# A change to a kernel

A Trainium2 kernel in raw Bass. Each change is traced through the code before it is run; then its result is given, and at the end why.

## The inputs

From the reference program:

~~~python
D_MODEL = 1024
BATCH = 1
SEQ = 1024
DEPTH = 1
DEC_BATCH = 8
DEC_SEQ = 1
PAST_LEN = 256
PAGE_SIZE = 128
SSM_INNER = 2 * D_MODEL
SSM_HEAD_DIM = 64
SSM_HEADS = SSM_INNER // SSM_HEAD_DIM
SSM_GROUPS = 4
SSM_STATE = 128
SSM_CONV = 4
SSM_CHUNK = 128
SSM_GN = SSM_GROUPS * SSM_STATE
SSM_CONV_DIM = SSM_INNER + 2 * SSM_GN
ATTN_HEAD_DIM = 64
ATTN_HEADS = D_MODEL // ATTN_HEAD_DIM
ATTN_KV_HEADS = 4
ATTN_WIDTH = ATTN_HEADS * ATTN_HEAD_DIM
IDX_HEADS = 4
IDX_DIM = 64
IDX_WEIGHT_SCALE = IDX_HEADS ** -0.5 * IDX_DIM ** -0.5
TOPK_MAX = 256
Q_BLOCK = 128
ROPE_THETA = 10000.0
FFN_HIDDEN = ((8 * D_MODEL + 3 * 256 - 1) // (3 * 256)) * 256
NORM_EPS = 1e-6
IN_SPLITS = (SSM_INNER, SSM_INNER, SSM_GN, SSM_GN, SSM_HEADS,
             ATTN_WIDTH, ATTN_KV_HEADS * ATTN_HEAD_DIM, ATTN_KV_HEADS * ATTN_HEAD_DIM,
             IDX_HEADS * IDX_DIM, IDX_DIM, IDX_HEADS, D_MODEL, D_MODEL)
IN_DIM = sum(IN_SPLITS)
kernel_name = 'ssd_dsa_gated_hybrid_step'
~~~

The reference program's inputs, by name, type and shape:

~~~text
x_prompt: float32 [1, 1024, 1024]
x_sample: float32 [8, 1, 1024]
cache_k: float32 [1, 20, 128, 4, 64]
cache_v: float32 [1, 20, 128, 4, 64]
cache_kidx: float32 [1, 20, 128, 64]
state_conv: float32 [1, 8, 3, 3072]
state_ssm: float32 [1, 8, 32, 64, 128]
page_table: int32 [8, 2]
c_prompt: float32 [1, 1024]
c_sample: float32 [8, 1024]
w_ada: float32 [1, 1024, 6144]
b_ada: float32 [1, 6144]
norm1_g: float32 [1, 1024]
w_in: float32 [1, 1024, 9060]
conv_w: float32 [1, 4, 3072]
conv_b: float32 [1, 3072]
dt_bias: float32 [1, 32]
a_log: float32 [1, 32]
d_skip: float32 [1, 32]
ssm_norm_g: float32 [1, 2048]
w_proj_ssm: float32 [1, 2048, 1024]
w_proj_attn: float32 [1, 1024, 1024]
w_out: float32 [1, 1024, 1024]
norm2_g: float32 [1, 1024]
w_ffn_in: float32 [1, 1024, 5632]
w_ffn_out: float32 [1, 2816, 1024]
final_g: float32 [1024]
~~~

## The kernel

This version passes the check below. Parts that the changes do not touch are left out, as marked.

~~~python
from contextlib import ExitStack
import concourse.bass as bass
from concourse import mybir
F32 = mybir.dt.float32
F32R = mybir.dt.float32r
I32 = mybir.dt.int32
BF16 = mybir.dt.bfloat16
ALU = mybir.AluOpType
ACT = mybir.ActivationFunctionType
AX = mybir.AxisListType
P = 128
D = 1024
SEQ, DEC = 1024, 8
NT = SEQ + DEC
TT = SEQ // P
KB = D // P
TC, CW = 3, NT // 3
EPS = 1e-6
INNER, HEADS, HD, GROUPS, NST, CONV = 2048, 32, 64, 4, 128, 4
# ... lines 20 to 22 left out
AH, KVH = 16, 4
# ... lines 24 to 27 left out
TOPK = min(256, SEQ // 4)
STOPK = min(256, SKEYS // 4)
FFN = 2816
FB = FFN // P
# ... lines 32 to 34 left out
ATT_SCALE = HD ** -0.5
# ... lines 36 to 40 left out
def rows_of(t):
    return P if t < TT else DEC
class Chip:
    pass
def weight_slabs(A):
# ... lines 46 to 54 left out
    for i in range(ADA_FIRST):
        add("ada", (k8(0), cols(A["w_ada"], 256 * i, 256)))
# ... lines 57 to 65 left out
            add("gates", (k8(0), cols(A["w_ada"], 256 * (ADA_FIRST + 2 * i + j), 256)))
    for g in range(GROUPS):
        n = f"g{g}" if g else "gates"
        for i in range(2):
            add(n, (k8(0), cols(A["w_in"], C_X + GW * g + 256 * i, 256)))
        add(n, (k8(0, P), cols(A["w_in"], C_B + P * g, P)), (k8(P, P), cols(A["w_in"], C_C + P * g, P)))
        n = f"g{g}"
        for i in range(2):
            add(n, (k8(0), cols(A["w_in"], C_Z + GW * g + 256 * i, 256)))
    return slabs, span
def ring_landed(K, n):
    return K.landed[n % RING], 16 * sum(len(K.slabs[m]) for m in range(n % RING, n + 1, RING))
def ring_load(K, eng, stage, used):
    first, last = K.span[stage]
    for n in range(first + RING, min(last + RING, len(K.slabs))):
        eng.wait_ge(*used(n - RING - first))
        for place, src in K.slabs[n]:
# ... lines 83 to 91 stand in the diff
        c_rows = sb("c_rows", [9, D])
        c_silu = sb("c_silu", [9, D])
# ... lines 94 to 106 stand in the diff
            sp.dma_start(c_rows[1:9, :], A["c_sample"]).then_inc(c_in, 16)
            sp.dma_start(K.ident[:], A["k_ident"]).then_inc(K.ident_in, 16)
            for n in range(RING):
                for place, src in K.slabs[n]:
                    sp.dma_start(place(K.ring[:, n, :]), src).then_inc(K.landed[n], 16)
            sp.dma_start(mod[:, :], A["b_ada"][0, 0:2 * D].partition_broadcast(9)).then_inc(mod_b, 16)
            rows = ((0, 0, A["conv_w"][0].rearrange("i (b p) -> (i b) p", p=P), 96),
                    (0, 96, A["conv_b"][0].rearrange("(b p) -> b p", p=P), 24),
                    (1, 0, A["norm1_g"][0].rearrange("(b p) -> b p", p=P), 8),
                    (1, 8, A["norm2_g"][0].rearrange("(b p) -> b p", p=P), 8),
                    (1, 16, A["ssm_norm_g"][0].rearrange("(b p) -> b p", p=P), 16))
            for part, r0, src, n in rows:
                sp.dma_start(vec_rows[r0:r0 + n, part, :], src).then_inc(vec_in, 16)
            for dst, name in ((K.le, "k_le"), (K.gt, "k_gt"), (K.ones, "k_ones"), (K.diag_off, "k_diag_off")):
                sp.dma_start(dst[:], A[name]).then_inc(K.const_in, 16)
            for i, name in enumerate(("dt_bias", "a_log", "d_skip")):
# ... lines 123 to 260 stand in the diff
    n_slabs = last - first
    SMALL, QI, KK, V, Q0 = 0, 1, 2, 3, 4
    with ExitStack() as ctx:
        def sb(name, shape):
            return ctx.enter_context(nc.sbuf_tensor(name, shape, F32))
        stg = sb("stg", [P, 2, 9, 256])
        rot = sb("rot", [P, 2, 9, 256])
        tmp = sb("tmp", [P, 2, 256])
        gemm, out_of_ps = K.sem("qkv_in_psum"), K.sem("qkv_rows")
        t_a, t_b, rotated = K.sem("rope_cos_part"), K.sem("rope_sin_part"), K.sem("roped_tiles")
        dtT_ps, kept = K.sem("dtT_in_psum"), K.sem("sample_rows_kept")
        turned, moved = K.sem("qk_turned"), K.sem("qk_moved")
        ki_stored, k_stored, v_stored = (K.store_sem(n) for n in ("ki_stored", "k_stored", "v_stored"))
        block = ctx.enter_context(nc.Block())
        rope_cols = [(32, 1), (0, 4), (0, 4), None] + [(0, 4)] * 4
        roped_before = [9 * sum(1 for c in rope_cols[:s] if c) for s in range(n_slabs + 1)]
        def turns(s):
# ... lines 278 to 287 left out
            return [(lambda t, j=j: r[:, t, P * j:P * j + P], P,
                     [(full, T.qiT[:, j, :] if s == QI else T.qT[:, 2 * (s - Q0) + j, 0:SEQ])]) for j in range(2)]
        units = [(s, src, w, dst, h) for s in range(n_slabs) for src, w, dst in turns(s) for h in range(2)]
        units_before = [sum(1 for u in units if u[0] < s) for s in range(n_slabs + 1)]
        @block.sync
        def _(sp):
            for dst, name in ((K.cos, "k_cos"), (K.sin, "k_sin")):
                sp.dma_start(dst[:], A[name]).then_inc(K.const_in, 16)
            ring_load(K, sp, "qkv", lambda i: (gemm, 9 * i + 9) if i else (dtT_ps, 1))
        @block.gpsimd
        def _(pool):
            pool.wait_ge(rotated, roped_before[SMALL + 1])
            r = rot[:, SMALL % 2]
            pool.dma_start(A["kidx_prompt"][0, 0].rearrange("(t p) d -> p t d", p=P), r[:, 0:TT, 32:96]).then_inc(ki_stored, 16)
            pool.dma_start(A["kidx_sample"][0, :, 0], r[0:DEC, TT, 32:96]).then_inc(ki_stored, 16)
            pool.wait_ge(rotated, roped_before[KK + 1])
            r = rot[:, KK % 2]
            pool.dma_start(A["k_prompt"][0, 0].rearrange("(t p) g d -> p t (g d)", p=P), r[:, 0:TT, :]).then_inc(k_stored, 16)
            pool.dma_start(A["k_sample"][0, :, 0].rearrange("b g d -> b (g d)"), r[0:DEC, TT, :]).then_inc(k_stored, 16)
            pool.wait_ge(out_of_ps, 9 * (V + 1))
            pool.dma_start(A["v_prompt"][0, 0].rearrange("(t p) g d -> p t (g d)", p=P), T.v[:, 0:TT, :]).then_inc(v_stored, 16)
            pool.dma_start(A["v_sample"][0, :, 0].rearrange("b g d -> b (g d)"), T.v[0:DEC, TT, :]).then_inc(v_stored, 16)
            for done in (ki_stored, k_stored, v_stored):
                pool.wait_ge(done, 32)
        @block.scalar
        def _(act):
            def rows(s):
                for t in range(9):
                    r, n = rows_of(t), 100 if s == SMALL else 256
# ... lines 317 to 319 left out
                    dst = T.v[0:r, t, :] if s == V else stg[0:r, s % 2, t, 0:n]
                    nc.scalar.copy(dst, ps[0:r, (9 * s + t) % 4, 0:n]).then_inc(out_of_ps, 1)
            def turn_moves(s):
                for u in range(units_before[s], units_before[s + 1]):
                    _, _, _, places, h = units[u]
                    act.wait_ge(turned, u + 1)
                    for rows, dst in places:
                        mv = nc.scalar.copy(dst[:, 512 * h:512 * h + 512], ps[rows, 4 + u % 3, :])
                    mv.then_inc(moved, 1)
# ... lines 329 to 334 left out
        def _(dve):
            m = 0
            dve.wait_ge(K.const_in, 16 * 12)
            for s in range(n_slabs):
# ... lines 339 to 346 left out
                if s >= 2:
                    dve.wait_ge(turned, units_before[s - 1])
# ... lines 349 to 381 left out
        def _(pe):
            def gemm_slab(s):
# ... lines 384 to 386 left out
                pe.wait_ge(*ring_landed(K, n))
# ... lines 388 to 395 left out
            def turn_slab(s):
                for u in range(units_before[s], units_before[s + 1]):
                    _, src, w, _, h = units[u]
                    if u >= 3:
                        pe.wait_ge(moved, u - 2)
# ... lines 401 to 404 left out
                    mm.then_inc(turned, 1)
# ... lines 406 to 415 left out
BIAS_AT = [P * i * (i + 1) // 2 for i in range(TT + 1)]
def select(K, hT, T):
    nc, A, ps = K.nc, K.A, K.ps
    first, last = K.span["gates"]
    with ExitStack() as ctx:
        def sb(name, shape):
            return ctx.enter_context(nc.sbuf_tensor(name, shape, F32))
# ... lines 423 to 432 left out
        step = K.sem("select_step")
        score_step, score_done, picked = K.sem("score_step"), K.sem("score_done"), K.sem("keys_picked")
        mod_sum, mod_kept, mod_out = K.sem("mod_sums"), K.sem("mod_kept"), [K.store_sem(f"mod_stored{i}") for i in range(2)]
        block = ctx.enter_context(nc.Block())
# ... lines 437 to 453 left out
        def _(sp):
            def used(i):
                if i >= 24:
                    return xbc_sum, 2 * TC * (i - 23)
                return (mod_sum, 2 * (i // 3) + i % 3) if i % 3 else (gemm, 2 * TC * (i // 3 + 1))
            ring_load(K, sp, "gates", used)
        @block.gpsimd
        def _(pool):
# ... lines 462 to 466 left out
            for i in range(2, TT):
                L = P * (i + 1)
                sc = score[:, i % 2, 0:L]
# ... lines 470 to 479 left out
                v.tensor_tensor(sc[:, L - P:L], sc[:, L - P:L], K.diag_off[:], ALU.add).then_inc(score_done, 1)
        @block.tensor
        def _(pe):
            for kind, u in order:
# ... lines 484 to 494 left out
                else:
# ... lines 496 to 498 left out
                    if kind == "mod":
                        n = first + 3 * (u // 2) + 1 + u % 2
                        pe.wait_ge(*ring_landed(K, n))
# ... lines 502 to 506 left out
                    if kind == "xbc":
                        f, c = u // TC, u % TC
                        if u % (2 * TC) == 0:
                            pe.wait_ge(*ring_landed(K, first + 24 + f // 2))
# ... lines 511 to 525 left out
        def _(act):
            for kind, u in order:
                if kind == "index":
                    i, h = units[u]
                    L = P * (i + 1)
# ... lines 531 to 566 left out
        def _(dve):
# ... lines 568 to 576 left out
            for i in range(2, TT):
                L = P * (i + 1)
                sc, wk, e, cu = score[:, i % 2, 0:L], work[:, 0:L], eq[:, 0:L], cum[:, 0:L]
# ... lines 580 to 596 left out
def attend(K, T):
    nc, A, ps = K.nc, K.A, K.ps
    with ExitStack() as ctx:
        def sb(name, shape):
            return ctx.enter_context(nc.sbuf_tensor(name, shape, F32))
# ... lines 602 to 609 left out
        total, inv = sb("total", [P, 2, AH]), sb("inv", [P, 2, AH])
# ... lines 611 to 616 left out
        block = ctx.enter_context(nc.Block())
# ... lines 618 to 620 left out
        def chunks(i):
            L = P * (i + 1)
# ... lines 623 to 627 left out
        def _(sp):
            sp.dma_start(own_head[:], A["k_head"][0:AH, 0:D]).then_inc(head_in, 16)
# ... lines 630 to 662 left out
                events.append(("inv", tile(n) - 1, n))
# ... lines 664 to 666 left out
        for e, (kind, q, _) in enumerate(events):
# ... lines 668 to 673 left out
        def _(pe):
# ... lines 675 to 688 left out
            def turn(n):
                i = tile(n)
                pe.wait_ge(probs, n + 1)
                for q in range(turn_groups(n), turn_groups(n) + (1 if i < 4 else 2)):
                    e = seen["prob", q]
                    bank_free(pe, e)
                    b0 = 4 * (q - turn_groups(n))
                    for b in range(b0, min(b0 + 4, i + 1)):
                        mm = nc.tensor.transpose(ps[:, 4 + e % 3, P * (b - b0):P * (b - b0) + P],
                                                 prob[:, n % 2, P * b:P * b + P], K.ident[:])
                    mm.then_inc(t_ps, 1)
# ... lines 700 to 742 left out
        def _(dve):
            def logit(n):
                i = tile(n)
                L = P * (i + 1)
# ... lines 747 to 749 left out
                nc.vector.tensor_tensor_reduce(
                    out=prob[:, n % 2, 0:L], in0=ps[:, 2 * (n % 2):2 * (n % 2) + 2, :].rearrange("p a n -> p (a n)")[:, chunks(i)[0]:chunks(i)[0] + L],
                    in1=T.bias[:, BIAS_AT[i]:BIAS_AT[i] + L], scale=1.0, scalar=FAR, op0=ALU.add, op1=ALU.max,
                    accum_out=top[:, n % 2:n % 2 + 1]).then_inc(logits, 1)
# ... lines 754 to 767 left out
            def scale(i):
# ... lines 769 to 788 left out
        def _(act):
            e = 0
            def move(upto):
# ... lines 792 to 808 left out
            def exp(n):
                i, h = tile(n), n % AH
                L = P * (i + 1)
# ... lines 812 to 814 left out
                nc.scalar.activation(prob[:, n % 2, 0:L], prob[:, n % 2, 0:L], ACT.Exp, bias=nbias[:, n % 2:n % 2 + 1],
                                     scale=ATT_SCALE, accum_out=total[:, i % 2, h:h + 1]).then_inc(probs, 1)
# ... lines 817 to 821 left out
def attend_samples(K, T):
    nc, A, ps = K.nc, K.A, K.ps
    KP = 2
    with ExitStack() as ctx:
        def sb(name, shape, dt=F32):
            return ctx.enter_context(nc.sbuf_tensor(name, shape, dt))
# ... lines 828 to 841 left out
        stat = sb("sstat", [P, 4])
        table_in, who_in = K.sem("page_table_in"), K.sem("who_in")
        i_in, k_in, v_in = K.sem("index_pages_in"), K.sem("key_pages_in"), K.sem("value_pages_in")
        step = K.sem("sample_step")
# ... lines 846 to 851 left out
        block = ctx.enter_context(nc.Block())
# ... lines 853 to 1014 left out
def steps(K, S):
    nc, A, ps = K.nc, K.A, K.ps
    NC = TT * HEADS
    W = NC + DEC
    with ExitStack() as ctx:
        def sb(name, shape):
            return ctx.enter_context(nc.sbuf_tensor(name, shape, F32))
# ... lines 1022 to 1026 left out
        mod = sb("mod3", [9, 4 * D])
# ... lines 1028 to 1030 left out
        mod_in, modT_ps, modT_step = K.sem("mod3_in"), K.sem("modT_in_psum"), K.sem("modT_step")
        gate_ps, gate_done, gate_out = K.sem("gate_in_psum"), K.sem("gate_done"), K.sem("gate_stored")
        head_in, step = K.sem("head_in"), K.sem("dt_step")
# ... lines 1034 to 1036 left out
        block = ctx.enter_context(nc.Block())
        @block.sync
        def _(sp):
            sp.dma_start(head_x[:], A["k_head"]).then_inc(head_in, 16)
            sp.dma_start(mod[:], A["s_mod"]).then_inc(mod_in, 16)
            sp.dma_start(mod_bias[:], A["b_ada"][0, 2 * D:6 * D].partition_broadcast(9)).then_inc(mod_in, 16)
            sp.wait_ge(gate_done, 4)
            for b in range(4):
                r = P if b % 2 == 0 else DEC
                sp.dma_start(A["s_gates"][b, 0:r, :], gate_sb[0:r, b, :]).then_inc(gate_out, 16)
            sp.wait_ge(gate_out, 64)
# ... lines 1048 to 1064 left out
        def _(pool):
            pool.wait_ge(mod_in, 32)
            for c0, n in ((D, 2 * D), (0, D), (3 * D, D)):
                cols = slice(c0, c0 + n)
                nc.gpsimd.tensor_tensor(mod[:, cols], mod[:, cols], mod_bias[:, cols], ALU.add).then_inc(mod_done, 1)
# ... lines 1070 to 1147 left out
def ssm(K, hT, S):
    nc, A, ps = K.nc, K.A, K.ps
    first = K.span["g0"][0] - 3
    FBS = 6
    PW = CONV - 1 + NT
    with ExitStack() as ctx:
        def sb(name, shape):
            return ctx.enter_context(nc.sbuf_tensor(name, shape, F32))
# ... lines 1156 to 1177 left out
        stat = sb("ssm_stat", [P, 4, 2])
# ... lines 1179 to 1200 left out
        block = ctx.enter_context(nc.Block())
        here = [3, 3, 2, 2, 2, 2, 2, 2]
        before = [sum(here[:c]) for c in range(TT + 1)]
# ... lines 1204 to 1387 left out
            def turn(g, c):
                n = TT * g + c
                pe.wait_ge(ynormed, n + 1)
                pe.wait_ge(cb_done, 2 * min(n + 3, TT * (g + 1)))
                if c == TT - 1:
                    pe.wait_ge(yT_done, n)
                for j in range(4):
                    t = tr(ps[:, 0, P * j:P * j + P], y[:, c % 2, P * j:P * j + P], K.ident[:])
                t.then_inc(yT_ps, 1)
# ... lines 1397 to 1577 left out
        def _(dve):
# ... lines 1579 to 1607 left out
            for g in range(GROUPS):
# ... lines 1609 to 1724 left out
                def scale(c):
# ... lines 1726 to 1761 left out
class SplitRing:
    def __init__(self, K, ctx, kept):
# ... lines 1764 to 1766 left out
        self.raw = ctx.enter_context(nc.sbuf_tensor("w_raw", [P, 2, SLAB], F32))
# ... lines 1768 to 1771 left out
    def load(self, eng, n):
# ... lines 1773 to 1777 left out
        for at, src in parts:
            dst = self.raw[:, n % 2, :].rearrange("p (k n) -> p k n", n=256 if nk == KB else 512)
            w = src.shape[2]
            eng.dma_start(dst[:, 0:nk, at:at + w], src).then_inc(self.landed[n % 2], 16)
    def load_stage(self, eng, stage):
        first, last = self.span[stage]
# ... lines 1784 to 1796 left out
    def split_stage(self, pool, stage, used):
        first, last = self.span[stage]
# ... lines 1799 to 1807 left out
        mm = nc.tensor.matmul(out, al, bh, start=False, stop=(i == len(terms) - 1))
    return mm
def merge(K, W, merged):
    nc, A, ps = K.nc, K.A, K.ps
    first = W.span["merge"][0]
    PU = KB * TC
    NU = 3 * PU
    with ExitStack() as ctx:
        def sb(name, shape, dt=F32):
            return ctx.enter_context(nc.sbuf_tensor(name, shape, dt))
# ... lines 1818 to 1820 left out
        part = sb("m_part", [P, 2, CW])
# ... lines 1822 to 1824 left out
        block = ctx.enter_context(nc.Block())
# ... lines 1826 to 1828 left out
        def _(sp):
            for n in range(3):
                W.load(sp, n)
            W.load_stage(sp, "merge")
        @block.gpsimd
        def _(pool):
            W.split_slab(pool, first)
            W.split_stage(pool, "merge", lambda i: (gemm, 2 * TC * (i + 1)))
        @block.scalar
        def _(act):
            def load(q):
# ... lines 1840 to 1843 left out
                src = A["s_ssm"][KB * s:KB * s + KB] if s < 2 else A["s_att"]
# ... lines 1845 to 1915 left out
def project_out(K, W, merged, source):
    nc, A, ps = K.nc, K.A, K.ps
    first = W.span["out"][0]
    with ExitStack() as ctx:
        def sb(name, shape, dt=F32):
            return ctx.enter_context(nc.sbuf_tensor(name, shape, dt))
# ... lines 1922 to 1924 left out
        part = sb("o_part", [P, 2, 256])
        x_in, gate_in, gemm = K.sem("o_x_in"), K.sem("o_gate_in"), K.sem("o_sums")
        hi_done, split = K.sem("o_hi_done"), K.sem("o_split")
        part_done, added, out = K.sem("o_part_done"), K.sem("o_added"), K.sem("o_stored")
        block = ctx.enter_context(nc.Block())
# ... lines 1930 to 1932 left out
        def _(sp):
            for b in range(2):
                r = P if b == 0 else DEC
                sp.dma_start(gate[0:r, b, :], A["s_gates"][b, 0:r, :]).then_inc(gate_in, 16)
            for t in range(9):
                sp.dma_start(x[0:rows_of(t), t, :], source(t)).then_inc(x_in, 16)
            W.load_stage(sp, "out")
        @block.gpsimd
        def _(pool):
            W.split_stage(pool, "out", lambda i: (gemm, 9 * (i + 1)))
        @block.scalar
        def _(act):
            for t in range(9):
                nc.scalar.copy(hi[:, :, token_cols(t)], merged[:, :, token_cols(t)]).then_inc(hi_done, 1)
            for t in range(9):
                act.wait_ge(added, 27 + t + 1)
                act.dma_start(A["s_x1"][P * t:P * t + rows_of(t), :], x[0:rows_of(t), t, :]).then_inc(out, 16)
            act.wait_ge(out, 16 * 9)
        @block.tensor
        def _(pe):
            for s in range(4):
                wh, wl = W.pair(first + s)
                pe.wait_ge(W.split, first + s + 1)
                for t in range(9):
                    u, cols = 9 * s + t, token_cols(t)
                    if s == 0:
                        pe.wait_ge(split, t + 1)
                    if u >= 8:
                        pe.wait_ge(part_done, u - 7)
                    product(nc, ps[0:rows_of(t), u % 8, 0:256], [(hi[:, k, cols], lo[:, k, cols], wh[:, k, :], wl[:, k, :])
                                                                 for k in range(KB)]).then_inc(gemm, 1)
# ... lines 1964 to 1985 left out
def second_norm(K, W, x, hi, lo):
    nc, A, ps = K.nc, K.A, K.ps
    shift, scale = K.modT[:, 2, :, :], K.modT[:, 3, :, :]
    with ExitStack() as ctx:
        def sb(name, shape):
            return ctx.enter_context(nc.sbuf_tensor("n2" + name, shape, F32))
        xn = sb("xn", [P, 2, D])
        full = sb("full", [P, 2, KB, P])
        sq = sb("sq", [P, D])
        stat = sb("stat", [P, 4, 9])
        x_in, x_in_s = K.sem("n2x_in"), K.sem("n2x_in_odd")
        squared, mean, root, inv = K.sem("n2squared"), K.sem("n2mean"), K.sem("n2root"), K.sem("n2inv")
        scaled, turned, moved = K.sem("n2scaled"), K.sem("n2turned"), K.sem("n2moved")
        hi_done, split, extra = K.sem("n2hi"), K.sem("n2split"), K.sem("n2sample_step")
        x_ins = [x_in, x_in_s]
        block = ctx.enter_context(nc.Block())
        @block.sync
        def _(sp):
            for t in range(9):
                if t >= 2:
                    sp.wait_ge(squared, t - 1)
                sp.dma_start(x[0:rows_of(t), t, :], A["s_x1"][P * t:P * t + rows_of(t), :]).then_inc(x_ins[t % 2], 16)
        @block.scalar
        def _(act):
            def square(t):
                r = rows_of(t)
                act.wait_ge(x_ins[t % 2], 16 * (t // 2 + 1))
                if t:
                    act.wait_ge(squared, t)
                nc.scalar.activation(sq[0:r, :], x[0:r, t, :], ACT.Square,
                                     accum_out=stat[0:r, 0, t:t + 1]).then_inc(squared, 1)
                act.wait_ge(mean, t + 1)
                nc.scalar.activation(stat[0:r, 2, t:t + 1], stat[0:r, 1, t:t + 1], ACT.Sqrt).then_inc(root, 1)
            square(0)
            for t in range(TT):
# ... lines 2021 to 2023 left out
                for h in range(2):
                    act.wait_ge(turned, 2 * t + h + 1)
                    for j in range(4):
                        k = 4 * h + j
                        mv = nc.scalar.activation(full[:, t % 2, k, :], ps[:, 2 * (t % 2) + h, P * j:P * j + P],
                                                  ACT.Identity, bias=shift[:, k, 0:1], scale=scale[:, k, 0:1])
                    mv.then_inc(moved, 1)
        @block.vector
        def _(dve):
            v = nc.vector
            def divide(t):
                r = rows_of(t)
                dve.wait_ge(squared, t + 1)
                v.tensor_scalar(stat[0:r, 1, t:t + 1], stat[0:r, 0, t:t + 1], 1.0 / D, EPS, ALU.mult, ALU.add).then_inc(mean, 1)
                dve.wait_ge(root, t + 1)
                v.reciprocal(stat[0:r, 3, t:t + 1], stat[0:r, 2, t:t + 1]).then_inc(inv, 1)
                dve.wait_ge(inv, t + 1)
                if t >= 2:
                    dve.wait_ge(turned, 2 * (t - 1))
                v.tensor_scalar(xn[0:r, t % 2, :], x[0:r, t, :], stat[0:r, 3, t:t + 1], None, ALU.mult).then_inc(scaled, 1)
            def part(t):
                cols = slice(P * t, P * t + P)
                dve.wait_ge(moved, 2 * t + 2)
# ... lines 2047 to 2055 left out
            dve.wait_ge(turned, 2 * TT + 1)
            dve.wait_ge(split, TT - 1)
            hs, cols = full[:, 0, :, 0:DEC], slice(SEQ, NT)
            v.tensor_tensor(hs, ps[:, 4, 0:64].rearrange("p (k s) -> p k s", k=KB), scale[:, :, 1:9], ALU.mult).then_inc(extra, 1)
            dve.wait_ge(extra, 1)
            v.tensor_tensor(hs, hs, shift[:, :, 1:9], ALU.add).then_inc(extra, 1)
            dve.wait_ge(extra, 2)
            v.tensor_copy(hi[:, :, cols], hs).then_inc(extra, 1)
            dve.wait_ge(extra, 3)
            v.tensor_tensor(lo[:, :, cols], hs, hi[:, :, cols].bitcast(F32), ALU.subtract)
        @block.tensor
        def _(pe):
            for t in range(9):
                pe.wait_ge(scaled, t + 1)
                if t == TT:
# ... lines 2071 to 2073 left out
                    mm.then_inc(turned, 1)
                    break
                for h in range(2):
                    if t >= 2:
                        pe.wait_ge(moved, 2 * (t - 2) + h + 1)
# ... lines 2079 to 2082 left out
                    mm.then_inc(turned, 1)
def ffn(K, W, x, h_hi, h_lo):
    nc, A, ps = K.nc, K.A, K.ps
    first = W.span["ffn"][0]
    parts = ffn_parts()
    with ExitStack() as ctx:
        def sb(name, shape, dt=F32):
            return ctx.enter_context(nc.sbuf_tensor(name, shape, dt))
        a_hi, a_lo = sb("a_hi", [P, FPART, NT], F32R), sb("a_lo", [P, FPART, NT], F32R)
        silu, prod = sb("f_silu", [P, 2, CW]), sb("f_prod", [P, 2, CW])
        gate = sb("f_gate", [P, 2, D])
        fg = sb("final_g", [P, D])
        scaled = sb("f_scaled", [P, 2, 512])
        stat = sb("f_stat", [P, 4, 9])
        gate_in, g_in = K.sem("gate2_in"), K.sem("final_g_in")
        up, silu_done, act_done = K.sem("hidden_sums"), K.sem("silu_done"), K.sem("hidden_done")
        hi_done, split = K.sem("hidden_hi"), K.sem("hidden_split")
        down, free, added = K.sem("down_sums"), K.sem("down_bank_free"), K.sem("down_added")
        squared, mean, root, inv, done = (K.sem(n) for n in ("squared2", "mean2", "root2", "inv2", "y_done"))
        out = K.store_sem("y_stored")
        block = ctx.enter_context(nc.Block())
        @block.sync
        def _(sp):
            for b in range(2):
                r = P if b == 0 else DEC
                sp.dma_start(gate[0:r, b, :], A["s_gates"][2 + b, 0:r, :]).then_inc(gate_in, 16)
            sp.dma_start(fg[:], A["final_g"].partition_broadcast(P)).then_inc(g_in, 16)
            W.load_stage(sp, "ffn")
            for t in range(9):
                sp.wait_ge(done, t + 1)
                dst = A["y_prompt"][0, P * t:P * t + P, :] if t < TT else A["y_sample"][:, 0, :]
                sp.dma_start(dst, x[0:rows_of(t), t, :]).then_inc(out, 16)
            sp.wait_ge(out, 16 * 9)
        @block.gpsimd
        def _(pool):
            used, ups, downs = [], 0, 0
            for f0, nf in parts:
                used += [(up, ups + TC * (f + 1)) for f in range(nf)] + [(down, downs + 9), (down, downs + 18)]
                ups, downs = ups + TC * nf, downs + 18
            W.split_stage(pool, "ffn", used.__getitem__)
# ... lines 2123 to 2154 left out
        def _(act):
            for i in range(TC * FB):
# ... lines 2157 to 2159 left out
                nc.scalar.activation(silu[:, i % 2, :], ps[:, 2 * (i % 3), 0:CW], ACT.Silu).then_inc(silu_done, 1)
            for t in range(9):
                r = rows_of(t)
                act.wait_ge(added, 18 * len(parts) - 9 + t + 1)
                if t:
                    act.wait_ge(squared, t)
                nc.scalar.activation(ps[0:r, 4:6, :].rearrange("p a n -> p (a n)"), x[0:r, t, :], ACT.Square,
                                     accum_out=stat[0:r, 0, t:t + 1]).then_inc(squared, 1)
                act.wait_ge(mean, t + 1)
                nc.scalar.activation(stat[0:r, 2, t:t + 1], stat[0:r, 1, t:t + 1], ACT.Sqrt).then_inc(root, 1)
        @block.vector
        def _(dve):
            v = nc.vector
            def final(t):
                r = rows_of(t)
                dve.wait_ge(squared, t + 1)
                v.tensor_scalar(stat[0:r, 1, t:t + 1], stat[0:r, 0, t:t + 1], 1.0 / D, EPS, ALU.mult, ALU.add).then_inc(mean, 1)
                dve.wait_ge(root, t + 1)
                v.reciprocal(stat[0:r, 3, t:t + 1], stat[0:r, 2, t:t + 1]).then_inc(inv, 1)
                dve.wait_ge(inv, t + 1)
# ... lines 2180 to 2184 left out
            for f0, nf in parts:
                for f in range(nf):
                    for c in range(TC):
                        cols = slice(CW * c, CW * c + CW)
                        dve.wait_ge(silu_done, i + 1)
                        v.tensor_tensor(prod[:, i % 2, :], ps[:, 2 * (i % 3) + 1, 0:CW], silu[:, i % 2, :], ALU.mult).then_inc(act_done, 1)
# ... lines 2191 to 2193 left out
                        v.tensor_copy(a_hi[:, f, cols], prod[:, i % 2, :]).then_inc(hi_done, 1)
                        dve.wait_ge(hi_done, i + 1)
                        v.tensor_tensor(a_lo[:, f, cols], prod[:, i % 2, :], a_hi[:, f, cols].bitcast(F32), ALU.subtract).then_inc(split, 1)
                        i += 1
                last = f0 + nf == FB
                for h in range(2):
                    for t in range(9):
                        r, cols = rows_of(t), slice(512 * h, 512 * h + 512)
                        dve.wait_ge(down, d + 1)
                        v.tensor_tensor(scaled[0:r, d % 2, :], ps[0:r, 6 + d % 2, :], gate[0:r, t // TT, cols], ALU.mult).then_inc(free, 1)
# ... lines 2204 to 2206 left out
                        v.tensor_tensor(x[0:r, t, cols], x[0:r, t, cols], scaled[0:r, d % 2, :], ALU.add).then_inc(added, 1)
                        d += 1
                        if last and h and t:
                            final(t - 1)
            final(8)
def program(nc, A):
    K = Chip()
    K.nc, K.A = nc, A
    K.slabs, K.span = weight_slabs(A)
    A["s_sig"] = nc.dram_tensor("s_sig", (2 * KB, P, NT), F32, kind="Internal").ap()
    A["s_att"] = nc.dram_tensor("s_att", (KB, P, NT), F32, kind="Internal").ap()
    A["s_ssm"] = nc.dram_tensor("s_ssm", (2 * KB, P, SEQ), F32, kind="Internal").ap()
    A["s_x1"] = nc.dram_tensor("s_x1", (NT, D), F32, kind="Internal").ap()
    A["s_xbc"] = nc.dram_tensor("s_xbc", (6, P, NT), F32, kind="Internal").ap()
    A["s_mod"] = nc.dram_tensor("s_mod", (9, 4 * D), F32, kind="Internal").ap()
    A["s_gates"] = nc.dram_tensor("s_gates", (4, P, D), F32, kind="Internal").ap()
    with ExitStack() as ctx:
        def sb(name, shape, into=None):
            return (into or ctx).enter_context(nc.sbuf_tensor(name, shape, F32))
        K.lent = []
        kept = lambda name: ctx.enter_context(nc.semaphore(name))
# ... lines 2228 to 2230 left out
        def retire():
            with nc.Block() as block:
                @block.sync
                def _(sp):
                    for s in K.lent:
                        sp.sem_clear(s)
# ... lines 2237 to 2239 left out
        K.sem = lend
        stores = {n: kept(n) for n in (
            "ki_stored", "k_stored", "v_stored", "tail_rows_stored", "states_stored", "final_stored",
            "old_conv_rows_stored", "y_stored", "gate_out0", "gate_out1", "conv_state_in", "states_in",
            "ssm_yT_stored0", "ssm_yT_stored1",
            "mod_stored0", "mod_stored1")}
        K.store_sem = stores.__getitem__
        K.ps = ctx.enter_context(nc.psum_tensor("ps", [P, 8, 512], F32))
        K.landed = [kept(f"slab_landed{i}") for i in range(RING)]
        K.ident_in, K.const_in = kept("ident_in"), kept("const_in")
        K.ident = sb("ident", [P, P])
        K.vecs = sb("vecs", [P, 152])
        K.modT = sb("modT", [P, 4, KB, 9])
        K.cT = sb("cT", [P, KB, 9])
        K.ysT = sb("ysT", [P, INNER // P, DEC])
        xp, xs = A["x_prompt"][0], A["x_sample"][:, 0]
        def x_tile(t):
            return xp[P * t:P * t + P, :] if t < TT else xs
        with ExitStack() as first:
            K.ring = sb("ring", [P, RING, SLAB], first)
# ... lines 2260 to 2268 stand in the diff
                T.v = sb("v", [P, TT + 1, KVH * HD], att)
                T.wi = sb("wi", [P, TT + 1, IH], att)
                T.q_s, T.k_s = sb("q_s", [DEC, D], att), sb("k_s", [DEC, KVH * HD], att)
                T.qi_s, T.ki_s = sb("qi_s", [DEC, IH * HD], att), sb("ki_s", [DEC, HD], att)
                T.dt_raw, T.dtT_raw = K.dt_raw, K.dtT_raw
                with ExitStack() as keys:
                    T.kT = sb("kT", [P, KVH, SEQ], keys)
                    T.bias = keys.enter_context(nc.sbuf_tensor("sel_bias", [P, BIAS_AT[TT]], BF16))
                    with ExitStack() as index:
                        T.kiT, T.qiT = sb("kiT", [P, SEQ], index), sb("qiT", [P, 2, SEQ], index)
                        with ExitStack() as rope:
                            K.cos, K.sin = (sb(n, [P, TT + 1, HD], rope) for n in ("cos", "sin"))
                            project(K, hT, T)
                        select(K, hT, T)
                    attend(K, T)
                attend_samples(K, T)
            retire()
            with ExitStack() as rec:
# ... lines 2287 to 2291 left out
                ssm(K, hT, S)
            retire()
        with ExitStack() as second:
            W = SplitRing(K, second, lambda name: second.enter_context(nc.semaphore(name)))
            with ExitStack() as mix:
                merged = sb("merged", [P, KB, NT], mix)
                merge(K, W, merged)
                project_out(K, W, merged, x_tile)
            with ExitStack() as mlp:
                x1 = sb("x1", [P, 9, D], mlp)
                h_hi, h_lo = (mlp.enter_context(nc.sbuf_tensor(n, [P, KB, NT], F32R)) for n in ("h_hi", "h_lo"))
# ... lines 2303 to 2307 left out
_OUTS = [("y_prompt", (1, SEQ, D)), ("y_sample", (DEC, 1, D)),
         ("k_prompt", (1, 1, SEQ, KVH, HD)), ("v_prompt", (1, 1, SEQ, KVH, HD)), ("kidx_prompt", (1, 1, SEQ, HD)),
# ... lines 2310 to 2312 left out
def shape_constants():
# ... lines 2314 to 2317 left out
    inv = f(10000.0) ** (-np.arange(half, dtype=f) / f(half))
    pos = np.concatenate([np.arange(SEQ), np.full(P, PAST)]).astype(f)
    ang = (pos[:, None] * inv[None, :]).astype(f)
# ... lines 2321 to 2340 left out
    arrays, A = {}, {}
# ... lines 2342 to 2345 left out
        A[name] = nc.dram_tensor(f"in_{name}", a.shape, _mybir.dt.from_np(a.dtype), kind="ExternalInput").ap()
    for name, shape in _OUTS:
        A[name] = nc.dram_tensor(f"out_{name}", shape, F32, kind="ExternalOutput").ap()
# ... lines 2349 to 2351 left out
~~~

## The check

Each version is built for the chip and then run in the instruction-level simulator with its race detector on. The run must end, and the outputs must be finite and agree with the reference within bounds. A version can fail by a data race, a semaphore race, a deadlock, NaN or inf, wrong values, a read of memory that it has not written, or a refusal by the build. The simulator fills memory that was never written with NaN and refuses most reads of bytes that still belong to an earlier tile.

## Change 1, to the kernel above

~~~diff
--- before.py
+++ after.py
@@ -83,9 +83,11 @@
             eng.dma_start(place(K.ring[:, n % RING, :]), src).then_inc(K.landed[n % RING], 16)
 def slab_of(K, n, k=KB):
     return K.ring[:, n % RING, :].rearrange("p (k n) -> p k n", k=k)
-def modulation(K):
+def first_norm(K, hT, source):
     nc, A, ps = K.nc, K.A, K.ps
     first, last = K.span["ada"]
+    n_slabs = last - first
+    SUMS, VECS, MODT, TURNS = 0, 2, 3, 4
     with ExitStack() as ctx:
         def sb(name, shape):
             return ctx.enter_context(nc.sbuf_tensor(name, shape, F32))
@@ -94,13 +96,20 @@
         cT = K.cT
         mod = sb("mod", [9, 2 * D])
         vec_rows = sb("vec_rows", [P, 2, P])
-        c_in, vec_in, mod_b = K.sem("c_in"), K.sem("vec_in"), K.sem("mod_bias_in")
+        x = sb("n1x", [P, 9, D])
+        xn = sb("n1xn", [P, 2, D])
+        sq = sb("n1sq", [P, D])
+        stat = sb("n1stat", [P, 4, 9])
+        c_in, vec_in, mod_b, x_in = K.sem("c_in"), K.sem("vec_in"), K.sem("mod_bias_in"), [K.sem(f"x_in{t}") for t in range(9)]
         silu_done, cT_ps, cT_done = K.sem("c_silu_done"), K.sem("cT_in_psum"), K.sem("cT_done")
-        vec_ps = K.sem("vec_in_psum")
+        vec_ps, vecs_done = K.sem("vec_in_psum"), K.sem("vecs_done")
         prod, summed = K.sem("mod_product"), K.sem("mod_summed")
-        modT_ps, modT_done = K.sem("modT_in_psum"), K.sem("modT_done")
-        step = K.sem("mod_vector_step")
+        modT_ps, modT_step = K.sem("modT_in_psum"), K.sem("modT_step")
+        squared, mean, root, inv = K.sem("n1squared"), K.sem("n1mean"), K.sem("n1root"), K.sem("n1inv")
+        scaled, turned = K.sem("n1scaled"), K.sem("n1turned")
+        low_moved, high_moved, extra = K.sem("n1low_moved"), K.sem("n1high_moved"), K.sem("n1sample_step")
         block = ctx.enter_context(nc.Block())
+        turns_before = [2, 2, 2, 2, 1, 0, 0, 0]
         @block.sync
         def _(sp):
             sp.dma_start(c_rows[0:1, :], A["c_prompt"]).then_inc(c_in, 16)
@@ -123,138 +132,139 @@
                 sp.dma_start(K.heads_row[:, i, :], A[name][0].partition_broadcast(P)).then_inc(K.const_in, 16)
                 sp.dma_start(K.heads_col[:, i:i + 1], A[name][0].unsqueeze(1)).then_inc(K.const_in, 16)
             ring_load(K, sp, "ada", lambda i: (prod, i + 1))
+        @block.gpsimd
+        def _(pool):
+            for t in range(9):
+                pool.dma_start(x[0:rows_of(t), t, :], source(t)).then_inc(x_in[t], 16)
         @block.scalar
         def _(act):
+            def square(t):
+                r = rows_of(t)
+                act.wait_ge(x_in[t], 16)
+                if t:
+                    act.wait_ge(squared, t)
+                nc.scalar.activation(sq[0:r, :], x[0:r, t, :], ACT.Square, accum_out=stat[0:r, 0, t:t + 1]).then_inc(squared, 1)
+                act.wait_ge(mean, t + 1)
+                nc.scalar.activation(stat[0:r, 2, t:t + 1], stat[0:r, 1, t:t + 1], ACT.Sqrt).then_inc(root, 1)
+            def move_high(t):
+                act.wait_ge(turned, 2 * t + 2)
+                nc.scalar.copy(hT[:, 4:8, P * t:P * t + P],
+                               ps[:, TURNS + 2 * (t % 2) + 1, :].rearrange("p (k n) -> p k n", k=4)).then_inc(high_moved, 1)
             act.wait_ge(c_in, 32)
             nc.scalar.activation(c_silu[:], c_rows[:], ACT.Silu).then_inc(silu_done, 1)
+            square(0)
+            for t in range(TT):
+                square(t + 1)
+                move_high(t)
+            act.wait_ge(modT_step, 3)
+            act.wait_ge(low_moved, TT)
+            act.wait_ge(high_moved, TT)
+            for k in range(4, KB):
+                nc.scalar.activation(hT[:, k, 0:SEQ], hT[:, k, 0:SEQ], ACT.Identity, bias=K.modT[:, 0, k, 0:1],
+                                     scale=K.modT[:, 1, k, 0:1])
+        @block.vector
+        def _(dve):
+            v = nc.vector
+            def divide(t):
+                r = rows_of(t)
+                dve.wait_ge(squared, t + 1)
+                v.tensor_scalar(stat[0:r, 1, t:t + 1], stat[0:r, 0, t:t + 1], 1.0 / D, EPS, ALU.mult, ALU.add).then_inc(mean, 1)
+                dve.wait_ge(root, t + 1)
+                v.reciprocal(stat[0:r, 3, t:t + 1], stat[0:r, 2, t:t + 1]).then_inc(inv, 1)
+                dve.wait_ge(inv, t + 1)
+                if t >= 2:
+                    dve.wait_ge(turned, 2 * (t - 1))
+                v.tensor_scalar(xn[0:r, t % 2, :], x[0:r, t, :], stat[0:r, 3, t:t + 1], None, ALU.mult).then_inc(scaled, 1)
+            def move_low(t):
+                dve.wait_ge(turned, 2 * t + 1)
+                v.tensor_copy(hT[:, 0:4, P * t:P * t + P],
+                              ps[:, TURNS + 2 * (t % 2), :].rearrange("p (k n) -> p k n", k=4)).then_inc(low_moved, 1)
+            def add_bias(i):
+                dve.wait_ge(prod, i + 1)
+                v.tensor_tensor(mod[:, 256 * i:256 * i + 256], ps[0:9, SUMS + i % 2, 0:256],
+                                mod[:, 256 * i:256 * i + 256], ALU.add).then_inc(summed, 1)
+            dve.wait_ge(cT_ps, 1)
+            v.tensor_copy(cT[:].rearrange("p k s -> p (k s)"), ps[:, VECS, 0:72]).then_inc(cT_done, 1)
+            dve.wait_ge(mod_b, 16)
+            divide(0)
+            t = 0
+            for i in range(n_slabs):
+                for _ in range(turns_before[i]):
+                    if t + 1 < 9:
+                        divide(t + 1)
+                    if t < TT:
+                        move_low(t)
+                    t += 1
+                add_bias(i)
+            dve.wait_ge(vec_ps, 1)
+            v.tensor_copy(K.vecs[:], ps[:, VECS, 0:152]).then_inc(vecs_done, 1)
+            dve.wait_ge(modT_ps, 1)
+            v.tensor_copy(K.modT[:, 0:2].rearrange("p a k s -> p (a k s)"), ps[:, MODT, 0:144]).then_inc(modT_step, 1)
+            dve.wait_ge(vecs_done, 1)
+            dve.wait_ge(modT_step, 1)
+            sc = K.modT[:, 1, :, :]
+            v.tensor_scalar(sc, sc, 1.0, None, ALU.add).then_inc(modT_step, 1)
+            dve.wait_ge(modT_step, 2)
+            g = K.vecs[:, 120:128].unsqueeze(2).to_broadcast([P, KB, 9])
+            v.tensor_tensor(sc, sc, g, ALU.mult).then_inc(modT_step, 1)
+            dve.wait_ge(modT_step, 3)
+            dve.wait_ge(low_moved, TT)
+            for k in range(4):
+                v.tensor_scalar(hT[:, k, 0:SEQ], hT[:, k, 0:SEQ], K.modT[:, 1, k, 0:1], K.modT[:, 0, k, 0:1],
+                                ALU.mult, ALU.add)
+            dve.wait_ge(turned, 2 * TT + 1)
+            hs = hT[:, :, SEQ:NT]
+            v.tensor_tensor(hs, ps[:, TURNS, 0:64].rearrange("p (k s) -> p k s", k=KB),
+                            K.modT[:, 1, :, 1:9], ALU.mult).then_inc(extra, 1)
+            dve.wait_ge(extra, 1)
+            v.tensor_tensor(hs, hs, K.modT[:, 0, :, 1:9], ALU.add)
         @block.tensor
         def _(pe):
+            tr = nc.tensor.transpose
+            def turn(t):
+                pe.wait_ge(scaled, t + 1)
+                if t >= 2:
+                    pe.wait_ge(low_moved, t - 1)
+                    if t < TT:
+                        pe.wait_ge(high_moved, t - 1)
+                if t == TT:
+                    for k in range(KB):
+                        mm = tr(ps[:, TURNS, 8 * k:8 * k + 8], xn[0:DEC, t % 2, P * k:P * k + P], K.ident[0:DEC, 0:DEC])
+                    mm.then_inc(turned, 1)
+                    return
+                for h in range(2):
+                    for j in range(4):
+                        k = 4 * h + j
+                        mm = tr(ps[:, TURNS + 2 * (t % 2) + h, P * j:P * j + P], xn[:, t % 2, P * k:P * k + P], K.ident[:])
+                    mm.then_inc(turned, 1)
             pe.wait_ge(K.ident_in, 16)
             pe.wait_ge(silu_done, 1)
             for k in range(KB):
-                mm = nc.tensor.transpose(ps[:, 7, 9 * k:9 * k + 9], c_silu[:, P * k:P * k + P], K.ident[0:9, 0:9])
+                mm = tr(ps[:, VECS, 9 * k:9 * k + 9], c_silu[:, P * k:P * k + P], K.ident[0:9, 0:9])
             mm.then_inc(cT_ps, 1)
             pe.wait_ge(cT_done, 1)
-            for n in range(first, last):
-                i = n - first
+            t = 0
+            for i in range(n_slabs):
+                for _ in range(turns_before[i]):
+                    turn(t)
+                    t += 1
+                n = first + i
                 pe.wait_ge(*ring_landed(K, n))
                 if i >= 2:
                     pe.wait_ge(summed, i - 1)
                 for k in range(KB):
-                    mm = nc.tensor.matmul(ps[0:9, i % 2, 0:256], cT[:, k, :], slab_of(K, n)[:, k, :],
+                    mm = nc.tensor.matmul(ps[0:9, SUMS + i % 2, 0:256], cT[:, k, :], slab_of(K, n)[:, k, :],
                                           start=(k == 0), stop=(k == KB - 1))
                 mm.then_inc(prod, 1)
             pe.wait_ge(vec_in, 80)
-            nc.tensor.transpose(ps[:, 4, 0:120], vec_rows[0:120, 0, :], K.ident[0:120, 0:120])
-            nc.tensor.transpose(ps[:, 4, 120:152], vec_rows[0:32, 1, :], K.ident[0:32, 0:32]).then_inc(vec_ps, 1)
-            pe.wait_ge(summed, last - first)
-            for a, part in enumerate((0, 1)):
+            tr(ps[:, VECS, 0:120], vec_rows[0:120, 0, :], K.ident[0:120, 0:120])
+            tr(ps[:, VECS, 120:152], vec_rows[0:32, 1, :], K.ident[0:32, 0:32]).then_inc(vec_ps, 1)
+            pe.wait_ge(summed, n_slabs)
+            for part in range(2):
                 for k in range(KB):
-                    mm = nc.tensor.transpose(ps[:, 5, (8 * a + k) * 9:(8 * a + k) * 9 + 9],
-                                             mod[:, D * part + P * k:D * part + P * k + P], K.ident[0:9, 0:9])
+                    mm = tr(ps[:, MODT, (8 * part + k) * 9:(8 * part + k) * 9 + 9],
+                            mod[:, D * part + P * k:D * part + P * k + P], K.ident[0:9, 0:9])
             mm.then_inc(modT_ps, 1)
-        @block.vector
-        def _(dve):
-            dve.wait_ge(cT_ps, 1)
-            nc.vector.tensor_copy(cT[:].rearrange("p k s -> p (k s)"), ps[:, 7, 0:72]).then_inc(cT_done, 1)
-            dve.wait_ge(mod_b, 16)
-            for i in range(last - first):
-                dve.wait_ge(prod, i + 1)
-                nc.vector.tensor_tensor(mod[:, 256 * i:256 * i + 256], ps[0:9, i % 2, 0:256],
-                                        mod[:, 256 * i:256 * i + 256], ALU.add).then_inc(summed, 1)
-            dve.wait_ge(vec_ps, 1)
-            nc.vector.tensor_copy(K.vecs[:], ps[:, 4, 0:152]).then_inc(step, 1)
-            dve.wait_ge(modT_ps, 1)
-            nc.vector.tensor_copy(K.modT[:, 0:2].rearrange("p a k s -> p (a k s)"), ps[:, 5, 0:144]).then_inc(step, 1)
-            dve.wait_ge(step, 2)
-            sc = K.modT[:, 1, :, :]
-            nc.vector.tensor_scalar(sc, sc, 1.0, None, ALU.add).then_inc(step, 1)
-            dve.wait_ge(step, 3)
-            g = K.vecs[:, 120:128].unsqueeze(2).to_broadcast([P, KB, 9])
-            nc.vector.tensor_tensor(sc, sc, g, ALU.mult)
-def norm_stage(K, tag, which, hT, source):
-    nc, ps = K.nc, K.ps
-    with ExitStack() as ctx:
-        def sb(name, shape):
-            return ctx.enter_context(nc.sbuf_tensor(tag + name, shape, F32))
-        x = sb("x", [P, 3, D])
-        xn = sb("xn", [P, 2, D])
-        sq = sb("sq", [P, D])
-        stat = sb("stat", [P, 4, 9])
-        x_in = [K.sem(f"{tag}x_in{i}") for i in range(3)]
-        squared, mean, root, inv = K.sem(tag + "squared"), K.sem(tag + "mean"), K.sem(tag + "root"), K.sem(tag + "inv")
-        scaled, turned, moved = K.sem(tag + "scaled"), K.sem(tag + "turned"), K.sem(tag + "moved")
-        extra = K.sem(tag + "sample_scaled")
-        block = ctx.enter_context(nc.Block())
-        @block.sync
-        def _(sp):
-            for t in range(9):
-                if t >= 3:
-                    sp.wait_ge(scaled, t - 2)
-                    sp.wait_ge(squared, t - 2)
-                sp.dma_start(x[0:rows_of(t), t % 3, :], source(t)).then_inc(x_in[t % 3], 16)
-        @block.scalar
-        def _(act):
-            def square(t):
-                r = rows_of(t)
-                act.wait_ge(x_in[t % 3], 16 * (t // 3 + 1))
-                if t:
-                    act.wait_ge(squared, t)
-                nc.scalar.activation(sq[0:r, :], x[0:r, t % 3, :], ACT.Square,
-                                     accum_out=stat[0:r, 0, t:t + 1]).then_inc(squared, 1)
-                act.wait_ge(mean, t + 1)
-                nc.scalar.activation(stat[0:r, 2, t:t + 1], stat[0:r, 1, t:t + 1], ACT.Sqrt).then_inc(root, 1)
-            def move(t):
-                for h in range(2):
-                    act.wait_ge(turned, 2 * t + h + 1)
-                    for j in range(4):
-                        k = 4 * h + j
-                        mv = nc.scalar.activation(hT[:, k, P * t:P * t + P], ps[:, 2 * (t % 2) + h, P * j:P * j + P],
-                                                  ACT.Identity, bias=K.modT[:, 2 * which, k, 0:1],
-                                                  scale=K.modT[:, 2 * which + 1, k, 0:1])
-                    mv.then_inc(moved, 1)
-            square(0)
-            for t in range(TT):
-                square(t + 1)
-                move(t)
-        @block.vector
-        def _(dve):
-            for t in range(9):
-                r = rows_of(t)
-                dve.wait_ge(squared, t + 1)
-                nc.vector.tensor_scalar(stat[0:r, 1, t:t + 1], stat[0:r, 0, t:t + 1], 1.0 / D, EPS,
-                                        ALU.mult, ALU.add).then_inc(mean, 1)
-                dve.wait_ge(root, t + 1)
-                nc.vector.reciprocal(stat[0:r, 3, t:t + 1], stat[0:r, 2, t:t + 1]).then_inc(inv, 1)
-                dve.wait_ge(inv, t + 1)
-                if t >= 2:
-                    dve.wait_ge(turned, 2 * (t - 1))
-                nc.vector.tensor_scalar(xn[0:r, t % 2, :], x[0:r, t % 3, :], stat[0:r, 3, t:t + 1], None,
-                                        ALU.mult).then_inc(scaled, 1)
-            dve.wait_ge(turned, 2 * TT + 1)
-            hs = hT[:, :, SEQ:NT]
-            nc.vector.tensor_tensor(hs, ps[:, 4, 0:64].rearrange("p (k s) -> p k s", k=KB),
-                                    K.modT[:, 2 * which + 1, :, 1:9], ALU.mult).then_inc(extra, 1)
-            dve.wait_ge(extra, 1)
-            nc.vector.tensor_tensor(hs, hs, K.modT[:, 2 * which, :, 1:9], ALU.add).then_inc(extra, 1)
-        @block.tensor
-        def _(pe):
-            for t in range(9):
-                pe.wait_ge(scaled, t + 1)
-                if t == TT:
-                    for k in range(KB):
-                        mm = nc.tensor.transpose(ps[:, 4, 8 * k:8 * k + 8], xn[0:DEC, t % 2, P * k:P * k + P],
-                                                 K.ident[0:DEC, 0:DEC])
-                    mm.then_inc(turned, 1)
-                    break
-                for h in range(2):
-                    if t >= 2:
-                        pe.wait_ge(moved, 2 * (t - 2) + h + 1)
-                    for j in range(4):
-                        k = 4 * h + j
-                        mm = nc.tensor.transpose(ps[:, 2 * (t % 2) + h, P * j:P * j + P],
-                                                 xn[:, t % 2, P * k:P * k + P], K.ident[:])
-                    mm.then_inc(turned, 1)
 def project(K, hT, T):
     nc, A, ps = K.nc, K.A, K.ps
     first, last = K.span["qkv"]
@@ -2260,9 +2270,8 @@
             K.le, K.gt, K.ones, K.diag_off = (sb(n, [P, P], first) for n in ("le", "gt", "ones", "diag_off"))
             K.heads_row, K.heads_col = sb("heads_row", [P, 3, HEADS], first), sb("heads_col", [HEADS, 3], first)
             K.dt_raw, K.dtT_raw = sb("dt_raw", [P, TT, HEADS], first), sb("dtT_raw", [HEADS, DEC], first)
-            modulation(K)
             hT = sb("hT", [P, KB, NT], first)
-            norm_stage(K, "n1", 0, hT, x_tile)
+            first_norm(K, hT, x_tile)
             with ExitStack() as att:
                 T = Chip()
                 T.qT = sb("qT", [P, KB, NT], att)
~~~

### Trace

1. The hunks in order.
- `modulation` becomes `first_norm(K, hT, source)`, adding `n_slabs` and bank names `SUMS, VECS, MODT, TURNS = 0, 2, 3, 4`.
- Buffers: `n1x` [128,9,1024], `n1xn`, `n1sq`, `n1stat`. Semaphores: nine `x_in`, `vecs_done`, `modT_step`, the norm counters, `low_moved`, `high_moved`, `extra`.
- `turns_before = [2, 2, 2, 2, 1, 0, 0, 0]`.
- A gpsimd block loads all nine x tiles.
- Scalar: `square`, `move_high`, then in-place modulation of `hT` k 4..7.
- Vector: `divide`, `move_low`, `add_bias` interleaved, then the modulation vector, `hT` k 0..3 and the sample columns.
- Tensor: `turn` interleaved with slab products; banks moved 7→2, 4→2, 5→3.
- `norm_stage` is removed.
- `program`: `hT` is allocated before the single call.

2. Trip counts. `mod` has 2048 columns and each slab writes 256 at `256 * i`. The complete modulation transpose needs 8 slabs, and the `turns_before` list has 8 entries. A different `n_slabs` would already have left `mod` short or out of bounds. The list sums to 9, so `turn(0)` to `turn(8)` all run. On Vector, t = 0..7 give `divide(1..8)` and `move_low(0..7)`, and t = 8 does neither. With `divide(0)` in front, `scaled` reaches 9 and `low_moved` 8.

3. x loads. Every tile has its own slot of `x[.., t, :]` and its own semaphore, so no reuse wait is needed. `act.wait_ge(x_in[t], 16)` covers the full increment. Vector reads `x` after `squared >= t + 1`, an activation that itself waited for the load. Tile 8 loads, squares and scales only 8 rows. `turn(8)` reads `xn[0:DEC, 0, ..]`, the rows `divide(8)` wrote. No unwritten rows are read. The DMA has no cast, so the gpsimd queue takes it, as it would also take one with a cast.

4. Could the four queues lock? First trips:
- ACT: `square(0)`, `square(1)`, `move_high(0)`, `square(2)`, `move_high(1)`.
- Vector: `divide(0)`, `divide(1)`, `move_low(0)`, `divide(2)`, `move_low(1)`, `add_bias(0)`.
- PE: `turn(0)`, `turn(1)`, slab 0, `turn(2)`.

`turn(0)` needs `scaled` 1 and `turn(1)` needs 2, both before any wait on `turned`. `divide(2)` needs `squared` 3, which comes after `move_high(0)`, which needs `turned` 2 from `turn(0)`. `divide(2)` itself waits for `turned >= 2`. `move_low(1)` needs `turned` 3 from `turn(1)`. `add_bias(0)` needs `prod` 1, and PE reaches slab 0 with nothing left from Vector. No cycle in this trip.

5. Middle trip, i = 2. PE is at `turn(4)`: `scaled` 5 came from `divide(4)` in trip 1, and `low_moved` 3 and `high_moved` 3 need tiles 0..2. Vector runs `move_low(2)` in trip 1, and ACT runs `move_high(2)` before `square(4)`. `turn(5)` needs `scaled` 6 from Vector's first item of this trip, `divide(5)`. That needs `squared` 6, after `move_high(3)` and `turned` 8, which `turn(3)` gave in trip 1. Slab 2 waits for `summed >= 1`, given in trip 0. Vector's `add_bias(2)` waits for `prod` 3. Clear.

6. Last trips. i = 3: `turn(6)` uses `scaled` 7 from trip 2, and `turn(7)` uses `scaled` 8 from `divide(7)`. `divide(8)` waits for `turned >= 14`, which is `turn(6)` complete, and for `squared` 9, after `move_high(6)` at `turned` 14. `move_low(7)` needs 15. i = 4: `turn(8)` needs `scaled` 9 and `low_moved` 7, and raises `turned` to 17. The final Vector wait `2 * TT + 1` is 17. ACT's tail needs `high_moved` 8, its own moves, `low_moved` 8, and `modT_step` 3, whose Vector chain waits only on PE. PE's tail waits on `vec_in` 80 (five loads) and `summed` 8. Nothing there waits on ACT's tail. The sync queue waits only on `prod`, and its earlier loads are issued without a wait.

7. PSUM banks 4 to 7. Tile t uses banks 4+2(t%2) and the next. `turn(t)` for t ≥ 2 waits for both moves of tile t-2 (`low_moved >= t - 1`, `high_moved >= t - 1`). Does `turn(8)`, which skips the high wait, touch a bank ACT still reads? It writes only bank 4, whose last reader is `move_low(6)`, the seventh low move. ACT may still be in bank 7. Vector reads bank 4 or 6 once `turned >= 2t + 1`, while PE writes the adjacent bank for h = 1. The Trainium skill's PSUM page says that different banks run clean. That matmuls complete in program order makes the increment on the fourth transpose cover all four.

8. Banks 0 to 3. `SUMS + i % 2` is guarded by `summed >= i - 1`: slab 2 waits for add 0, slab 7 for add 5. Bank 2 is written with cT, read by Vector, and `cT_done` is awaited before anything else on PE; the vec transposes reuse it much later, and Vector waits for `vec_ps`. Bank 3 is written while Vector may read bank 2. Each product's `start` clears bits of its own bank only, and no accumulation stays open over a turn in that bank.

9. Same-engine hazards on Vector. `mean`→`root`→`inv` waits stand between the stat ops. `xn[t % 2]` is rewritten after `turned >= 2(t-1)`, both halves of tile t-2. `K.vecs` is awaited by `vecs_done`; the three `modT` ops are chained by `modT_step` 1, 2, 3. The in-place low modulation waits for `low_moved` 8, and the pointer scalars are complete at 3. The sample product raises `extra`, and Vector waits for `extra` 1 before `hs` is read back. All SBUF operands start at partition 0, so no pair straddles quadrants.

10. ACT and Vector on `hT`. Does one engine modulate columns the other still writes? ACT touches k 4..7, columns 0..1023, after its `high_moved` wait, which also closes its own read-after-write. Vector touches k 0..3 over the same columns, and columns 1024..1031 of all k. The regions are disjoint. `sq` overwrites are closed by `act.wait_ge(squared, t)`. The last writes carry no increment; `project` starts in another `nc.Block()`, the same boundary that orders the old unsignalled `sc` multiply before ScalarE's reads of `K.modT`.

11. Values. `modT[:, 0]` is the shift and `modT[:, 1]` is (scale+1)·g. ACT uses scale and bias accordingly, and Vector uses mult with 1 then add with 0. This is the old formula applied after a plain fp32 copy. The vec offset 120:128 still holds norm1_g.

12. Resources. The temporaries are 36+8+4+4+4+8+1 KiB, about 65 KiB, beside `hT`. The later stage holds stg, rot, `qT`, `kT`, v and qiT beside the same `hT` and ring, over 100 KiB, so this stage is not the peak. Semaphores rise from 23 to 30. The `lend` body is left out; whether a semaphore raised by the gpsimd queue and lent again after `retire` matters cannot be read. `sp.sem_clear(s)` runs in a later block, after every `x_in` wait.

13. Weighing. No fault is found in the printed lines. The riskiest new access is `turn(8)` into bank 4 without a high wait, closed by `pe.wait_ge(low_moved, t - 1)` with t = 8. Next is the split in-place modulation, closed by `low_moved`, `high_moved` and `modT_step` 3. The remaining doubt is the unseen lending of semaphores. The forecast is a pass.

Verdict before the run: it passes the check (chance of passing: 86 in 100).

### Result

The version passed the check. It also gave the right result on a Trainium2 chip.

## Why change 1 passed

A near version failed with a semaphore race:

~~~text
SemaphoreRace: Activation (I-107) waits for semaphore $124 x_in0 >= 16, which can be met by Pool (I-78) (incremented it to 16) and also by Pool (I-84) (incremented it to 48): on hardware the wait may pass after either.
~~~

From that version to this one:

~~~diff
--- before.py
+++ after.py
@@ -101,5 +101,5 @@
         sq = sb("n1sq", [P, D])
         stat = sb("n1stat", [P, 4, 9])
-        c_in, vec_in, mod_b, x_in = K.sem("c_in"), K.sem("vec_in"), K.sem("mod_bias_in"), [K.sem(f"x_in{i}") for i in range(3)]
+        c_in, vec_in, mod_b, x_in = K.sem("c_in"), K.sem("vec_in"), K.sem("mod_bias_in"), [K.sem(f"x_in{t}") for t in range(9)]
         silu_done, cT_ps, cT_done = K.sem("c_silu_done"), K.sem("cT_in_psum"), K.sem("cT_done")
         vec_ps, vecs_done = K.sem("vec_in_psum"), K.sem("vecs_done")
@@ -120,9 +120,4 @@
                     sp.dma_start(place(K.ring[:, n, :]), src).then_inc(K.landed[n], 16)
             sp.dma_start(mod[:, :], A["b_ada"][0, 0:2 * D].partition_broadcast(9)).then_inc(mod_b, 16)
-            ring_load(K, sp, "ada", lambda i: (prod, i + 1))
-        @block.gpsimd
-        def _(pool):
-            for t in range(9):
-                pool.dma_start(x[0:rows_of(t), t, :], source(t)).then_inc(x_in[t % 3], 16)
             rows = ((0, 0, A["conv_w"][0].rearrange("i (b p) -> (i b) p", p=P), 96),
                     (0, 96, A["conv_b"][0].rearrange("(b p) -> b p", p=P), 24),
@@ -131,15 +126,20 @@
                     (1, 16, A["ssm_norm_g"][0].rearrange("(b p) -> b p", p=P), 16))
             for part, r0, src, n in rows:
-                pool.dma_start(vec_rows[r0:r0 + n, part, :], src).then_inc(vec_in, 16)
+                sp.dma_start(vec_rows[r0:r0 + n, part, :], src).then_inc(vec_in, 16)
             for dst, name in ((K.le, "k_le"), (K.gt, "k_gt"), (K.ones, "k_ones"), (K.diag_off, "k_diag_off")):
-                pool.dma_start(dst[:], A[name]).then_inc(K.const_in, 16)
+                sp.dma_start(dst[:], A[name]).then_inc(K.const_in, 16)
             for i, name in enumerate(("dt_bias", "a_log", "d_skip")):
-                pool.dma_start(K.heads_row[:, i, :], A[name][0].partition_broadcast(P)).then_inc(K.const_in, 16)
-                pool.dma_start(K.heads_col[:, i:i + 1], A[name][0].unsqueeze(1)).then_inc(K.const_in, 16)
+                sp.dma_start(K.heads_row[:, i, :], A[name][0].partition_broadcast(P)).then_inc(K.const_in, 16)
+                sp.dma_start(K.heads_col[:, i:i + 1], A[name][0].unsqueeze(1)).then_inc(K.const_in, 16)
+            ring_load(K, sp, "ada", lambda i: (prod, i + 1))
+        @block.gpsimd
+        def _(pool):
+            for t in range(9):
+                pool.dma_start(x[0:rows_of(t), t, :], source(t)).then_inc(x_in[t], 16)
         @block.scalar
         def _(act):
             def square(t):
                 r = rows_of(t)
-                act.wait_ge(x_in[t % 3], 16 * (t // 3 + 1))
+                act.wait_ge(x_in[t], 16)
                 if t:
                     act.wait_ge(squared, t)
~~~

The change most easily breaks in the x loads. The gpsimd queue issues all nine, with no wait between them. A wait then proves that its own tile landed only if no load in flight that it does not count can raise its semaphore. `K.sem(f"x_in{t}") for t in range(9)` gives each load its own counter, and `act.wait_ge(x_in[t], 16)` asks for the full increment of one DMA.

The near version had three counters. Tiles 0, 3 and 6 all raised `x_in0`, so `x_in0 >= 16` for tile 0 could be met by I-78, and also by I-84, which raised it to 48. I-84 is likely the load of tile 6; the message does not name tiles.

The removed `norm_stage` used `x_in[t % 3]` too. There `sp.wait_ge(scaled, t - 2)` and `sp.wait_ge(squared, t - 2)` stood before load t. Tile t-3 had therefore been waited for and read before its counter rose again. With nine slots of x those waits went, and so did their protection.

The rule is in the message, and in the Trainium skill's DMA page: two DMAs in flight on one semaphore can fill each other's count. Vector is covered through `squared`, which follows the same wait.

The trace in hindsight. The forecast was right. Step 3 decided it: own slot, own semaphore, full increment of 16. It did not say that the removed `norm_stage` waits had also kept one load in flight per semaphore. Recounted: 30 semaphores against 23, about 65 KiB of temporaries, `turned` ending at 17, and `low_moved >= 7` before `turn(8)` writes bank 4.

Step 12 left the lending of semaphores open, since the `lend` body is left out; the pass and the chip run settle it for this program. Step 2 inferred `n_slabs` 8, since `ADA_FIRST` is not printed, and step 12 took the peak from printed tiles only.

To carry over. When a change gives every load its own buffer and drops the slot-reuse waits, check whether those waits also kept one DMA in flight per semaphore. If they did, give each load its own semaphore, wait only for the sum of all of them, or order each later load after the earlier load's wait or after the increments which that wait counts.
